# A change to a kernel

A Trainium2 kernel in raw Bass. Each change is traced through the code before it is run; then its result is given, and at the end why.

## The inputs

From the reference program:

~~~python
D_MODEL = 1024
BATCH = 1
SEQ = 1024
DEPTH = 2
CHUNK = 64
Q_BLOCK = 128
N_MIXERS = 3
EXPAND = 2
D_INNER = EXPAND * D_MODEL
N_HEADS = 16
HEAD_DIM = D_INNER // N_HEADS
MLA_Q_RANK = 256
MLA_KV_RANK = 128
MLA_NOPE_DIM = 128
MLA_ROPE_DIM = 64
MLA_V_DIM = D_INNER // N_HEADS
ROPE_BASE = 10000.0
FORGET_BIAS = 3.0
EPS = 1e-6
NEG = -1e30
kernel_name = 'hybrid_stickbreak_mla_forgetting_trunk'
_drawn_inputs = setup_inputs
def setup_inputs(seed: int = 0) -> dict:
    key = jax.random.key(seed)
    ks = iter(jax.random.split(key, 32))
    def w(shape):
        return jax.random.normal(next(ks), shape, jnp.float32) * shape[0] ** -0.5
    def gain(n):
        return 1.0 + 0.02 * jax.random.normal(next(ks), (n,), jnp.float32)
    x = jax.random.normal(next(ks), (BATCH, SEQ, D_MODEL), jnp.float32)
    offsets = jax.random.randint(next(ks), (BATCH,), 0, 64) * CHUNK
    positions = (offsets[:, None] + jnp.arange(SEQ)[None, :]).astype(jnp.int32)
    mla_in = MLA_Q_RANK + MLA_KV_RANK + MLA_ROPE_DIM + D_INNER
    return {
        'x': x,
        'positions': positions,
        'ln0': gain(D_MODEL),
        'w_in0': w((D_MODEL, 4 * D_INNER)),
        'w_out0': w((D_INNER, D_MODEL)),
        'ln1': gain(D_MODEL),
        'w_in1': w((D_MODEL, mla_in)),
        'q_norm1': gain(MLA_Q_RANK),
        'w_qb1': w((MLA_Q_RANK, N_HEADS * (MLA_NOPE_DIM + MLA_ROPE_DIM))),
        'kv_norm1': gain(MLA_KV_RANK),
        'w_kvb1': w((MLA_KV_RANK, N_HEADS * (MLA_NOPE_DIM + MLA_V_DIM))),
        'w_out1': w((D_INNER, D_MODEL)),
        'ln2': gain(D_MODEL),
        'w_in2': w((D_MODEL, 4 * D_INNER + N_HEADS)),
        'b_f2': FORGET_BIAS + 0.1 * jax.random.normal(next(ks), (N_HEADS,), jnp.float32),
        'w_out2': w((D_INNER, D_MODEL)),
        'ln3': gain(D_MODEL),
        'w_in3': w((D_MODEL, 4 * D_INNER)),
        'w_out3': w((D_INNER, D_MODEL)),
        'final_norm': gain(D_MODEL),
    }
def setup_inputs(seed=0):
    import zlib
    import numpy as np
    out = dict(_drawn_inputs(seed))
    spreads = {}
    factors = {'ln0': 4.897, 'ln1': 8.0, 'q_norm1': 8.0, 'kv_norm1': 8.0, 'final_norm': 2.836}
    for name, (base, spread) in spreads.items():
        noise = np.random.default_rng([zlib.crc32(name.encode()), seed]).standard_normal(out[name].shape)
        drawn = base * np.exp(spread * noise) if base else spread * noise
        out[name] = __import__('jax').numpy.asarray(drawn.astype(out[name].dtype))
    for name, factor in factors.items():
        out[name] = (out[name] * factor).astype(out[name].dtype)
    return out
~~~

## The kernel

This version passes the check below. Parts that the changes do not touch are left out, as marked.

~~~python
from contextlib import ExitStack
import concourse.bass as bass
from concourse import mybir
F32 = mybir.dt.float32
F32R = mybir.dt.float32r
I32 = mybir.dt.int32
ALU = mybir.AluOpType
ACT = mybir.ActivationFunctionType
AX_X = mybir.AxisListType.X
P = 128
BANK = 512
D = 1024
TOK = 1024
KT = D // P
TT = TOK // P
HEADS = 16
HD = 128
D_INNER = HEADS * HD
HALVES = TOK // BANK
QG = BANK // P
CHUNK = 64
Q_RANK, KV_RANK, ROPE = 256, 128, 64
QKT = Q_RANK // P
HALF_ROPE = ROPE // 2
LAT = Q_RANK + KV_RANK + ROPE
# ... lines 26 to 30 left out
def at_least(eng, sem, value):
    if isinstance(value, int) and value <= 0:
        return
    eng.wait_ge(sem, value)
def settled(eng, value):
    return value if isinstance(value, int) else eng.snap(value)
def products(w_hi, w_lo, x_hi, x_lo):
    return ((w_lo, x_hi), (w_hi, x_lo), (w_hi, x_hi))
class Chip:
    def __init__(self, nc, ctx, tag):
        self.nc, self.ctx, self.tag = nc, ctx, tag
    def sb(self, name, shape, dt=F32, side=None):
        return self.ctx.enter_context(self.nc.sbuf_tensor(f"{self.tag}_{name}", shape, dt,
                                                          side=side))
    def psum(self, name, shape):
        return self.ctx.enter_context(self.nc.psum_tensor(f"{self.tag}_{name}", shape, F32))
    def sem(self, name):
        return self.ctx.enter_context(self.nc.semaphore(f"{self.tag}_{name}"))
def build_constants(nc, c, outer):
    ident = outer.sb("ident", [P, P])
    strict = outer.sb("strict", [P, P])
    zero = outer.sb("zero", [P, 1])
# ... lines 53 to 69 left out
def split_on_pool(pool, raw, hi, lo, zero, done, before):
    zeros = zero[:].broadcast_to([P, raw.shape[1]]) if len(raw.shape) == 2 else \
        zero[:].unsqueeze(2).broadcast_to([P, raw.shape[1], raw.shape[2]])
    pool.tensor_tensor(hi, raw, zeros, ALU.add).then_inc(done, 1)
    pool.wait_ge(done, 2 * before + 1)
    pool.tensor_tensor(lo, raw, hi.bitcast(F32), ALU.subtract).then_inc(done, 1)
class StickWeights:
    UNITS = 4
    KEY, VAL, QRY, GATE = range(UNITS)
    PART = {QRY: 0, KEY: 1, VAL: 2, GATE: 3}
    SLOT = {KEY: 0, VAL: 1, QRY: 2, GATE: 1}
    def __init__(self, c, w_in):
        self.raw = c.sb("w_raw", [P, 2, KT, P])
        self.hi = c.sb("w_hi", [P, 3, KT, P], F32R)
        self.lo = c.sb("w_lo", [P, 3, KT, P], F32R)
# ... lines 85 to 99 left out
class LatentWeights:
    CHUNK = 2
# ... lines 102 to 104 left out
        self.hi, self.lo = (hold.sb(n, [P, KT, LAT], F32R, side="right") for n in ("wl_hi", "wl_lo"))
# ... lines 106 to 108 left out
        self.rows = w_in.rearrange("(k p) n -> p k n", p=P)
# ... lines 110 to 116 left out
        tiles = slice(n * self.CHUNK, (n + 1) * self.CHUNK)
# ... lines 118 to 122 left out
        self.hi, self.lo = (c.sb(n, [P, QKT + 1, P], F32R) for n in ("ws_hi", "ws_lo"))
# ... lines 124 to 165 left out
        c.sem(n) for n in ("gain_in", "squared", "var_done", "root_done", "linked", "scaled",
                           "turned", "hi_done", "lo_done"))
# ... lines 168 to 231 left out
def build_stick_heads(nc, c, weights, ident, strict, zero, hT_hi, hT_lo, og,
                      og_out, og_dram, operands):
    KEY, VAL, QRY, GATE = weights.KEY, weights.VAL, weights.QRY, weights.GATE
    UNITS, SLOT = weights.UNITS, weights.SLOT
# ... lines 236 to 242 left out
    k_hi, k_lo = c.sb("k_hi", [P, 2 * TOK], F32R), c.sb("k_lo", [P, 2 * TOK], F32R)
    v_cols = c.sb("v_cols", [P, TOK])
    v_hi, v_lo = c.sb("v_hi", [P, TT, HD], F32R), c.sb("v_lo", [P, TT, HD], F32R)
# ... lines 246 to 254 left out
    pv = c.psum("pv", [P, BANK])
    (proj_done, proj_hi, proj_free, z_done, masked, skip_done, take_done, scan_done, w_done,
     wT_done, wT_hi_done, wT_lo_done, vT_done, vT_hi_done, vT_lo_done, pv_done, og_done) = (c.sem(n) for n in (
         "proj_done", "proj_hi", "proj_free", "z_done", "masked",
         "skip_done", "take_done",
         "scan_done", "w_done", "wT_done", "wT_hi_done", "wT_lo_done", "vT_done", "vT_hi_done",
         "vT_lo_done", "pv_done", "og_done"))
    def half_cols(half):
        return slice(half * BANK, (half + 1) * BANK)
# ... lines 264 to 273 left out
    with nc.Block() as block:
# ... lines 275 to 293 left out
        def _(pool):
            def split(j, u):
                before, j0 = {GATE: (VAL, j), VAL: (GATE, j - 1)}.get(u, (u, j - 1))
# ... lines 297 to 303 left out
        def _(pe):
            def project(j, v):
# ... lines 306 to 310 left out
                for kt in range(KT):
                    for n, (w, h) in enumerate(products(w_hi, w_lo, hT_hi, hT_lo)):
                        mm = pe.matmul(pj[:, v % 2, :], w[:, SLOT[u], kt, :],
# ... lines 314 to 316 left out
            def scores(i, s):
# ... lines 318 to 321 left out
                queries = slice(s * P, (s + 1) * P)
                for c0 in range(0, n_keys, BANK):
                    width = min(BANK, n_keys - c0)
                    for n, (q, k) in enumerate(products(q_hi, q_lo, k_hi, k_lo)):
                        mm = pe.matmul(z[:, c0:c0 + width], q[:, queries],
# ... lines 327 to 329 left out
            def turn_weights(i, s):
                pe.wait_ge(w_done, TT * i + s + 1)
                at_least(pe, wT_lo_done, TT * i + s)
                for kb in range(s + 1):
                    mm = pe.transpose(wT[:, kb, :], take[:, s % 2, kb * P:(kb + 1) * P], ident[:])
                mm.then_inc(wT_done, 1)
            def turn_values(i, half):
                pe.wait_ge(proj_free, PROJ * i + (STEP_OF[VAL, half] + 1))
                at_least(pe, vT_lo_done, HALVES * i + half)
                for b in range(QG):
                    t = half * QG + b
                    mm = pe.transpose(vT[:, b, :], v_cols[:, t * P:(t + 1) * P], ident[:])
                mm.then_inc(vT_done, 1)
            def mix(i, group):
# ... lines 344 to 347 left out
                for kb in range(blocks):
                    q0 = max(kb - QG * group, 0) * P
                    for n, (v, w) in enumerate(products(v_hi, v_lo, wT_hi, wT_lo)):
                        mm = pe.matmul(pv[:, q0:BANK], v[:, kb, :], w[:, kb, q0:BANK],
# ... lines 352 to 371 left out
        def _(act):
            def project_hi(j, v):
# ... lines 374 to 377 left out
                bank = pj[:, v % 2, :]
# ... lines 379 to 417 left out
        def _(dve):
            def project_lo(j, v):
                u, half = PLAN[v]
                bank = pj[:, v % 2, :]
# ... lines 422 to 453 left out
            def values_lo(i, half):
                tiles = slice(half * QG, (half + 1) * QG)
                dve.wait_ge(vT_hi_done, HALVES * i + half + 1)
                dve.tensor_tensor(v_lo[:, tiles, :], vT[:], v_hi[:, tiles, :].bitcast(F32),
                                  ALU.subtract).then_inc(vT_lo_done, 1)
            def weights_lo(i, s):
                q0 = (s % QG) * P
                dve.wait_ge(wT_hi_done, TT * i + s + 1)
                dve.tensor_tensor(wT_lo[:, 0:s + 1, q0:q0 + P], wT[:, 0:s + 1, :],
                                  wT_hi[:, 0:s + 1, q0:q0 + P].bitcast(F32),
                                  ALU.subtract).then_inc(wT_lo_done, 1)
            def gated(i, group):
                dve.wait_ge(pv_done, HALVES * i + group + 1)
                at_least(dve, og_out[group], 16 * i)
                dve.tensor_tensor(og[:, group, :], pv[:],
                                  gate[:, bass.ds((i % 2) * TOK + group * BANK, BANK)],
                                  ALU.mult).then_inc(og_done, 1)
# ... lines 471 to 486 left out
def build_out(nc, c, operands, og_out, x_dram, gain_dram, x_save=None, ident=None,
              zero=None, hT_hi=None, hT_lo=None, latent=None, out_dram=None):
# ... lines 489 to 493 left out
    else:
        gain = c.sb("gain", [P, KT])
        xn = c.sb("xn", [P, TT, D])
        turned, hT_hi_done, hT_lo_done = (c.sem(n) for n in ("turned", "hT_hi_done",
# ... lines 498 to 504 left out
    (x_in, hi_done, og_lo_done, w_lo_done, mm_done, added, saved, gain_in, squared, var_done,
     root_done, linked, normed) = (
        c.sem(n) for n in ("x_in", "hi_done", "og_lo_done", "w_lo_done", "mm_done", "added",
                           "saved", "gain_in", "squared", "var_done", "root_done", "linked",
                           "normed"))
    BANKS = 2 * QG
# ... lines 511 to 516 left out
    def heads(eng, half, work, under=None):
# ... lines 518 to 534 left out
    with nc.Block() as block:
        @block.sync
        def _(sp):
# ... lines 538 to 542 left out
            def load_x(t):
                sp.dma_start(x_sb[:, bass.ds(t, 1), :].rearrange("p a n -> p (a n)"),
                             x_dram[bass.ds(t * P, P), :]).then_inc(x_in, 16)
# ... lines 546 to 558 left out
            for group in range(HALVES):
                sp.wait_ge(og_out[group], 16 * HEADS)
# ... lines 561 to 579 left out
        def _(pool):
            def work(n, slot, half):
                pool.wait_ge(hi_done, 2 * n + 1)
                slot_free(pool, n, half)
                pool.tensor_tensor(w_lo[:, slot, :], w_raw[slot][:],
                                   w_hi[:, slot, :].bitcast(F32), ALU.subtract).then_inc(w_lo_done, 1)
# ... lines 586 to 598 left out
        def _(act):
            def work(n, slot, half):
                act.wait_ge(raw_in[slot], n * 16 + (32 - slot * 16))
                slot_free(act, n, half)
                act.activation(w_hi[:, slot, :], w_raw[slot][:], ACT.Copy).then_inc(hi_done, 1)
                act.activation(og_hi[:, slot, :], og_raw[slot][:], ACT.Copy).then_inc(hi_done, 1)
# ... lines 605 to 613 left out
            def under(t, k):
                if k == 0:
                    t = settled(act, t)
                    act.wait_ge(added, BANKS)
                    act.activation(squares(t), x_sb[:, bass.ds(t, 1), :]
                                   .rearrange("p a n -> p (a n)"), ACT.Square,
                                   accum_out=sq_sum[:, bass.ds(t, 1)]).then_inc(squared, 1)
# ... lines 621 to 643 left out
        def _(dve):
            def work(n, slot, half):
                dve.wait_ge(hi_done, 2 * n + 2)
                slot_free(dve, n, half)
                dve.tensor_tensor(og_lo[:, slot, :], og_raw[slot][:],
                                  og_hi[:, slot, :].bitcast(F32), ALU.subtract).then_inc(og_lo_done, 1)
# ... lines 650 to 678 left out
            def scale(t):
                rows = x_sb[:, bass.ds(t, 1), :].rearrange("p a n -> p (a n)")
# ... lines 681 to 683 left out
                else:
                    dve.tensor_scalar(xn[:, bass.ds(t, 1), :].rearrange("p a n -> p (a n)"), rows,
                                      rstd[:, bass.ds(t, 1)], None, ALU.mult).then_inc(normed, 1)
            dve.wait_ge(hi_done, 1)
            dve.tensor_tensor(w_lo[:, 0, :], w_raw[0][:], w_hi[:, 0, :].bitcast(F32),
                              ALU.subtract).then_inc(w_lo_done, 1)
# ... lines 690 to 709 left out
            if not final:
                for n, (half, kt) in enumerate(GROUPS):
                    dve.wait_ge(hT_hi_done, n + 1)
                    cols = slice(half * BANK, (half + 1) * BANK)
                    dve.scalar_tensor_tensor(hT_lo[:, kt, cols], y[:, n % BANKS, :],
                                             gain[:, kt:kt + 1], hT_hi[:, kt, cols].bitcast(F32),
                                             ALU.mult, ALU.subtract).then_inc(hT_lo_done, 1)
# ... lines 717 to 719 left out
        def _(pe):
            def work(n, slot, half):
# ... lines 722 to 725 left out
                for b in range(QG):
                    for col in range(2):
                        if first and half:
                            pe.wait_ge(added, 2 * b + col + 1)
                        for k, (o, w) in enumerate(products(og_hi, og_lo, w_hi, w_lo)):
                            mm = pe.matmul(y[:, 2 * b + col, :], o[:, slot, b * P:(b + 1) * P],
                                           w[:, slot, col * BANK:(col + 1) * BANK],
                                           start=(first and k == 0), stop=(last and k == 2))
                        if last:
                            mm.then_inc(mm_done, 1)
                if not last:
                    mm.then_inc(mm_done, 1)
# ... lines 738 to 741 left out
            if not final:
                for n, (half, kt) in enumerate(GROUPS):
# ... lines 744 to 749 left out
                    for q in range(QG):
                        mm = pe.transpose(y[:, n % BANKS, q * P:(q + 1) * P],
                                          xn[:, half * QG + q, kt * P:(kt + 1) * P], ident[:])
                    mm.then_inc(turned, 1)
def build_latents(nc, c, latent, small, zero, positions, inv_freq, q_norm, kv_norm, w_qb, ident, hT_hi, hT_lo,
# ... lines 755 to 780 left out
    (in_wr, in_small, in_gain, wr_done, mm_done, lat_done, squared,
     var_done, root_done, linked, scaled, angles, trig, turned, hi_done, lo_done, rotated_k,
     q_mm, q_mul, q_rot, pooled) = (c.sem(n) for n in (
# ... lines 784 to 786 left out
    q_out = [c.sem(f"q_out{s}") for s in range(OUT_SLOTS)]
# ... lines 788 to 799 left out
    KEY_BANKS = 4
    def stat(half, kind, b=None):
        c0 = (half * 2 + kind) * QG
        return slice(c0, c0 + QG) if b is None else slice(c0 + b, c0 + b + 1)
    with nc.Block() as block:
# ... lines 805 to 828 left out
        def _(pool):
            for k in range(QKT):
                pool.wait_ge(wr_done, k + 1)
                pool.tensor_tensor(wr_lo[:, k, :, :], wr_raw[:],
                                   wr_hi[:, k, :, :].bitcast(F32), ALU.subtract).then_inc(pooled, 1)
            small.split(pool, 0, zero)
            pool.wait_ge(turned, K_TURNS)
            for n in range(len(UNITS)):
# ... lines 837 to 840 left out
                pool.tensor_tensor(qr[:, out, :, 0, :], qc[:, s, :, 0, :], qs[:, s, :, 1, :],
                                   ALU.subtract).then_inc(q_rot, 1)
# ... lines 843 to 845 left out
        def _(pe):
            for t in range(TT):
                at_least(pe, squared, 2 * (t - KEY_BANKS + 1))
                for kt in range(KT):
                    for n, (h, w) in enumerate(products(hT_hi, hT_lo, wl_hi, wl_lo)):
                        mm = pe.matmul(banks[:, t % KEY_BANKS, 0:LAT], h[:, kt, t * P:(t + 1) * P],
                                       w[:, kt, :], start=(kt == 0 and n == 0),
                                       stop=(kt == KT - 1 and n == 2))
                mm.then_inc(mm_done, 1)
            def turn(n):
# ... lines 856 to 864 left out
                for b in range(QG):
# ... lines 866 to 868 left out
                    mm = pe.transpose(banks[:, n % KEY_BANKS, b * P:(b + 1) * P], src, ident[:])
                mm.then_inc(turned, 1)
            def unit(n):
# ... lines 872 to 876 left out
                for k in range(QKT):
                    for m, (h, w) in enumerate(products(qn_hi, qn_lo, wr_hi, wr_lo)):
                        mm = pe.matmul(banks[:, KEY_BANKS + n % 4, :], h[:, k, t * P:(t + 1) * P],
# ... lines 880 to 882 left out
                mm.then_inc(q_mm, 1)
# ... lines 884 to 886 left out
        def _(act):
# ... lines 888 to 891 left out
            for half in range(HALVES):
                for b in range(QG):
                    t = half * QG + b
                    act.wait_ge(mm_done, t + 1)
                    bank = banks[:, t % KEY_BANKS, :]
                    act.activation(lat[:, t, :], bank[:, 0:LAT], ACT.Copy).then_inc(lat_done, 1)
# ... lines 898 to 912 left out
            for n, (u, half) in enumerate(TURNS):
# ... lines 914 to 917 left out
                bank = banks[:, n % KEY_BANKS, :]
# ... lines 919 to 926 left out
        def _(dve):
# ... lines 928 to 981 left out
            def rotate_key(half):
# ... lines 983 to 988 left out
                for a in range(2):
                    dve.tensor_tensor(kr[:, ts, a, 0:HALF_ROPE], kc[:, ts, 0, :], ks[:, ts, 1, :],
                                      ALU.subtract).then_inc(rotated_k, 1)
                    dve.tensor_tensor(kr[:, ts, a, HALF_ROPE:ROPE], ks[:, ts, 0, :],
                                      kc[:, ts, 1, :], ALU.add).then_inc(rotated_k, 1)
            def turn(n):
# ... lines 995 to 997 left out
                bank = banks[:, n % KEY_BANKS, :]
                if u < QKT:
                    ins = dve.scalar_tensor_tensor(qn_lo[:, u, cols], bank, gain[:, u:u + 1],
                                                   qn_hi[:, u, cols].bitcast(F32), ALU.mult,
                                                   ALU.subtract)
                elif u < LAT_T:
                    ins = dve.scalar_tensor_tensor(kvn_lo[:, cols], bank, gain[:, u:u + 1],
                                                   kvn_hi[:, cols].bitcast(F32), ALU.mult,
                                                   ALU.subtract)
                else:
                    ins = dve.tensor_tensor(kr_lo[:, cols], bank, kr_hi[:, cols].bitcast(F32),
                                            ALU.subtract)
                ins.then_inc(lo_done, 1)
            def unit(n):
# ... lines 1012 to 1016 left out
                at_least(dve, q_rot, 2 * (n - SLOTS + 1))
# ... lines 1018 to 1032 left out
def build_mla_heads(nc, c, w_in, ws, w_kvb, ident, zero, hT_hi, hT_lo, qn_hi, qn_lo,
                    kvn_hi, kvn_lo, kr_hi, kr_lo, qr_dram, og, og_out, og_dram, operands):
# ... lines 1035 to 1039 left out
    assert ROPE_STACK == P
    wg_raw = c.sb("wg_raw", [P, 3, P])
    wg_hi, wg_lo = c.sb("wg_hi", [P, KT, P], F32R), c.sb("wg_lo", [P, KT, P], F32R)
    ws_hi, ws_lo = ws.hi, ws.lo
    wv_raw = c.sb("wv_raw", [P, HD])
    wv_hi, wv_lo = c.sb("wv_hi", [P, HD], F32R), c.sb("wv_lo", [P, HD], F32R)
# ... lines 1046 to 1053 stand in the diff
    top, neg_top, total, inverse = (c.sb(n, [P, TT]) for n in ("top", "neg_top", "total",
                                                               "inverse"))
    z = c.psum("z", [P, TOK])
    pT = c.psum("pT", [P, TT, P])
    small = c.psum("small", [P, 2, BANK])
    pv = c.psum("pv", [P, BANK])
# ... lines 1060 to 1079 stand in the diff
        return [(i + 1, s + AHEAD - TT)] if proj else []
    def first_bank(s):
        return s % 2 if s < QG else 0
    def blocks_before(i, s):
        return TT * i + (max(s - 1, 0) if s < QG else s)
    def prob_cols(s):
        c0 = BANK if 2 <= s < QG else 0
        return slice(c0, c0 + (s + 1) * P)
    def half_cols(half):
        return slice(half * BANK, (half + 1) * BANK)
# ... lines 1090 to 1095 left out
    with nc.Block() as block:
        @block.sync
        def _(sp):
            def load_gate(j, n):
                k0, count = CHUNKS[n]
                at_least(sp, w_split, 2 * (G_PARTS * j + n))
                sp.dma_start(wg_raw[:, 0:count, :],
                             w_cols[:, k0:k0 + count, bass.ds(j * HD + LAT, HD)])\
                    .then_inc(wg_in, 16)
            def load_values(j):
                at_least(sp, wv_split, 2 * j)
                sp.dma_start(wv_raw[:], w_kvb[:, bass.ds(j * (NOPE + HD) + NOPE, HD)])\
                    .then_inc(wv_in, 16)
            def load_rotated(j):
                if not (isinstance(j, int) and j == 0):
                    sp.wait_ge(small_mm, use(j - 2, R1))
                src = qr_rows[:, :, bass.ds(j * ROPE, ROPE)]
                for a in range(2):
                    sp.dma_start(qr_in[:, :, a, :], src).then_inc(qr_loaded, 16)
            def store(i, group):
                i = settled(sp, i)
                sp.wait_ge(og_done, HALVES * i + group + 1)
# ... lines 1118 to 1124 stand in the diff
                load_gate(j, 1)
                load_gate(j, 2)
# ... lines 1127 to 1132 stand in the diff
            load(0, True)
            with sp.Fori(1, HEADS - 1) as j:
                load(j, True)
            load(HEADS - 1, False)
            sp.wait_ge(og_out[0], 16)
            operands.load(sp, 0, 0, 0)
            store(HEADS - 1, 0)
            store(HEADS - 1, 1)
        @block.gpsimd
        def _(pool):
            def split_small(j):
# ... lines 1144 to 1153 stand in the diff
                    if not (isinstance(j, int) and j == 0):
                        pool.wait_ge(g_mm, HALVES * G_PARTS * (j - 1) + G_PARTS + n + 1)
                    split_on_pool(pool, wg_raw[:, 0:count, :], wg_hi[:, k0:k0 + count, :],
# ... lines 1157 to 1162 stand in the diff
            splits(HEADS - 1, False)
        @block.tensor
        def _(pe):
            def small_bank(i, n):
                at_least(pe, small_free, use(i, n) - 2)
                return small[:, n % 2, :]
            def keys(i, half):
                bank = small_bank(i, (K0, K1)[half])
                for m, (w, x) in enumerate(products(ws_hi, ws_lo, kvn_hi, kvn_lo)):
                    mm = pe.matmul(bank, w[:, QKT, :], x[:, half_cols(half)],
                                   start=(m == 0), stop=(m == 2))
                mm.then_inc(small_mm, 1)
            def queries(i, half):
                if half == 0:
                    pe.wait_ge(ws.split_done, 2 * i + 4)
                bank = small_bank(i, (Q0, Q1)[half])
                for k in range(QKT):
                    for m, (w, x) in enumerate(products(ws_hi, ws_lo, qn_hi, qn_lo)):
                        mm = pe.matmul(bank, w[:, k, :], x[:, k, half_cols(half)],
                                       start=(k == 0 and m == 0), stop=(k == QKT - 1 and m == 2))
                mm.then_inc(small_mm, 1)
            def rotated(i, half):
                if half == 0:
                    pe.wait_ge(qr_loaded, 32 * i + 64)
                bank = small_bank(i, (R0, R1)[half])
                for b in range(QG):
                    mm = pe.transpose(bank[:, b * P:(b + 1) * P],
# ... lines 1190 to 1205 stand in the diff
                    pe.wait_ge(w_split, 2 * (G_PARTS * i + n + 1))
                if n == 0:
                    at_least(pe, g_done, HALVES * i + half)
                for kt in range(k0, k0 + count):
                    for k, (w, h) in enumerate(products(wg_hi, wg_lo, hT_hi, hT_lo)):
                        mm = pe.matmul(g[:], w[:, kt, :], h[:, kt, half_cols(half)],
# ... lines 1212 to 1217 stand in the diff
                n_keys = (s + 1) * P
                rows = slice(s * P, (s + 1) * P)
                z0 = first_bank(s) * BANK
                for c0 in range(0, n_keys, BANK):
                    width = min(BANK, n_keys - c0)
# ... lines 1223 to 1234 stand in the diff
                c0 = prob_cols(s).start
                for kb in range(s + 1):
                    mm = pe.transpose(pT[:, b0 + kb, :],
                                      prob[:, s % 2, c0 + kb * P:c0 + (kb + 1) * P], ident[:])
# ... lines 1239 to 1256 stand in the diff
                    if first:
                        scores(i, AHEAD)
                        if not (isinstance(i, int) and i == 0):
                            mix(i - 1, 1)
                    if attend:
# ... lines 1262 to 1286 stand in the diff
                    out = qr[:, half_cols(half)]
                act.activation(out, small[:, n % 2, :], ACT.Copy).then_inc(small_hi, 1)
            def exps(i, s):
                n_keys = (s + 1) * P
                z0 = first_bank(s) * BANK
                act.wait_ge(neg_done, TT * i + s + 1)
                at_least(act, pT_done, TT * i + (min(s - 1, 0) if s < QG else s - 1))
                act.activation(prob[:, s % 2, prob_cols(s)], z[:, z0:z0 + n_keys], ACT.Exp,
                               bias=neg_top[:, s:s + 1], scale=MLA_SCALE,
                               accum_out=total[:, s:s + 1]).then_inc(exp_done, 1)
            def probs_hi(i, s):
                act.wait_ge(pT_done, TT * i + s + 1)
                q0 = (s % QG) * P
# ... lines 1300 to 1305 stand in the diff
                act.activation(gate[:, half, :], g[:], ACT.Tanh, scale=0.5).then_inc(g_tanh, 1)
            def step(i, attend, proj):
# ... lines 1308 to 1324 stand in the diff
                dve.wait_ge(small_hi, use(i, n))
# ... lines 1326 to 1337 stand in the diff
                    hi = lo = qr[ROPE:P, half_cols(half)]
                    src = small[ROPE:P, n % 2, :]
                dve.tensor_tensor(lo, src, hi.bitcast(F32), ALU.subtract).then_inc(small_free, 1)
            def maxima(i, s):
                n_keys = (s + 1) * P
# ... lines 1343 to 1351 left out
            def normalise(i, s):
                p = prob[:, s % 2, prob_cols(s)]
                dve.wait_ge(exp_done, TT * i + s + 1)
                dve.reciprocal(inverse[:, s:s + 1], total[:, s:s + 1]).then_inc(inv_done, 1)
                dve.wait_ge(inv_done, TT * i + s + 1)
                dve.tensor_scalar(p, p, inverse[:, s:s + 1], None, ALU.mult).then_inc(p_done, 1)
            def probs_lo(i, s):
                q0 = (s % QG) * P
                b0 = first_bank(s) * QG
                dve.wait_ge(pT_hi_done, TT * i + s + 1)
                dve.tensor_tensor(pT_lo[:, 0:s + 1, q0:q0 + P], pT[:, b0:b0 + s + 1, :],
                                  pT_hi[:, 0:s + 1, q0:q0 + P].bitcast(F32),
                                  ALU.subtract).then_inc(pT_lo_done, 1)
            def silu(i, half):
# ... lines 1366 to 1371 stand in the diff
                dve.wait_ge(g_done, HALVES * i + group + 1)
                dve.scalar_tensor_tensor(og[:, group, :], pv[:], 0.5, gate[:, group, :], ALU.mult,
                                         ALU.mult).then_inc(og_done, 1)
            def step(i, attend, proj):
                for s in range(TT):
                    before = not (isinstance(i, int) and i <= 0)
                    if attend:
                        if s + 1 < TT:
                            normalise(i, s + 1)
                        if s == QG:
# ... lines 1382 to 1403 stand in the diff
    og_dram = nc.dram_tensor("og_scratch", [HEADS, HD, TOK], F32, kind="Internal").ap()
    x1_dram = nc.dram_tensor("x1_scratch", [TOK, D], F32, kind="Internal").ap()
    qr_dram = nc.dram_tensor("qr_scratch", [TOK, HEADS * ROPE], F32, kind="Internal").ap()
    x_rows = x.rearrange("b t d -> (b t) d")
    out_rows = out.rearrange("b t d -> (b t) d")
    with ExitStack() as whole:
        shared = Chip(nc, whole, "all")
        with ExitStack() as ctx:
            ident, strict, zero = build_constants(nc, Chip(nc, ctx, "const"), shared)
        og = shared.sb("og", [P, HALVES, BANK])
        og_out = [[shared.sem(f"og_out{n}_{half}") for half in range(HALVES)] for n in range(2)]
        slot = (shared.sb("w_raw0", [P, D]), shared.sb("og_raw0", [P, BANK]))
        operands = [OutOperands(shared, n, slot, w, og_dram) for n, w in enumerate((w_out0, w_out1))]
        with ExitStack() as layer:
            h = Chip(nc, layer, "h0")
            hT_hi, hT_lo = h.sb("hT_hi", [P, KT, TOK], F32R), h.sb("hT_lo", [P, KT, TOK], F32R)
            weights = StickWeights(h, w_in0)
            with ExitStack() as ctx:
                build_norm(nc, Chip(nc, ctx, "norm0"), x_rows, ln0, ident, zero, hT_hi, hT_lo,
                           weights)
            with ExitStack() as ctx:
                build_stick_heads(nc, Chip(nc, ctx, "stick"), weights, ident, strict, zero,
                                  hT_hi, hT_lo, og, og_out[0], og_dram, operands[0])
        with ExitStack() as layer:
            h = Chip(nc, layer, "h1")
            hT_hi, hT_lo = h.sb("hT_hi", [P, KT, TOK], F32R), h.sb("hT_lo", [P, KT, TOK], F32R)
            with ExitStack() as until_latents:
                hold = Chip(nc, until_latents, "lat_w")
                with ExitStack() as ctx:
                    c = Chip(nc, ctx, "out0")
                    latent = LatentWeights(hold, c, w_in1)
                    build_out(nc, c, operands[0], og_out[0], x_rows, ln1, x_save=x1_dram,
                              ident=ident, zero=zero, hT_hi=hT_hi, hT_lo=hT_lo, latent=latent)
                qn_hi, qn_lo = (h.sb(n, [P, QKT, TOK], F32R) for n in ("qn_hi", "qn_lo"))
                kvn_hi, kvn_lo = (h.sb(n, [P, TOK], F32R) for n in ("kvn_hi", "kvn_lo"))
                kr_hi, kr_lo = (h.sb(n, [P, TOK], F32R) for n in ("kr_hi", "kr_lo"))
                ws = SmallWeights(h, w_qb1, w_kvb1)
                with ExitStack() as ctx:
                    build_latents(nc, Chip(nc, ctx, "lat"), latent, ws, zero, positions, inv_freq,
                                  q_norm1, kv_norm1, w_qb1, ident, hT_hi, hT_lo, qn_hi, qn_lo,
                                  kvn_hi, kvn_lo, kr_hi, kr_lo, qr_dram)
            with ExitStack() as ctx:
                build_mla_heads(nc, Chip(nc, ctx, "mla"), w_in1, ws, w_kvb1, ident, zero,
# ... lines 1447 to 1468 left out
~~~

## The check

Each version is built for the chip and then run in the instruction-level simulator with its race detector on. The run must end, and the outputs must be finite and agree with the reference within bounds. A version can fail by a data race, a semaphore race, a deadlock, NaN or inf, wrong values, a read of memory that it has not written, or a refusal by the build. The simulator fills memory that was never written with NaN and refuses most reads of bytes that still belong to an earlier tile. The race detector takes semaphore waits and drains, with what follows from them, as order. Queue order serves between TensorE's matmuls and transposes, except in the row-tile case below; on another engine it does not order a compute instruction's write after an earlier compute instruction's read, whatever the distance. It also counts as data races, when nothing orders them, two engines on one PSUM bank and 32-partition quadrant, reads included; two matmuls from different row tiles of one tiling mode into one bank and quadrant; and two Pool instructions in which different Q7 cores both read or both write the same 16 partitions, the cores being counted from each operand's start partition. A wait on an engine's compute instruction covers its earlier compute instructions. Most reads of SBUF or PSUM bytes last written under another tensor's name are refused, padding included.

## Change 1, to the kernel above

~~~diff
--- before.py
+++ after.py
@@ -1046,8 +1046,9 @@
     qr_in = c.sb("qr_in", [P, TT, 2, ROPE])
     qr = c.sb("qr", [P, TOK], F32R)
     q_hi, q_lo = c.sb("q_hi", [P, TOK], F32R), c.sb("q_lo", [P, TOK], F32R)
-    k_hi, k_lo = c.sb("k_hi", [P, 2 * TOK], F32R), c.sb("k_lo", [P, 2 * TOK], F32R)
-    v_hi, v_lo = c.sb("v_hi", [P, TT, HD], F32R), c.sb("v_lo", [P, TT, HD], F32R)
+    k_hi, k_lo = c.sb("k_hi", [P, TOK], F32R), c.sb("k_lo", [P, TOK], F32R)
+    lt_hi, lt_lo = c.sb("lt_hi", [P, TT, KV_RANK], F32R), c.sb("lt_lo", [P, TT, KV_RANK], F32R)
+    u_hi, u_lo = c.sb("u_hi", [P, BANK], F32R), c.sb("u_lo", [P, BANK], F32R)
     gate = c.sb("gate", [P, HALVES, BANK])
     prob = c.sb("prob", [P, 2, TOK])
     pT_hi, pT_lo = c.sb("pT_hi", [P, TT, BANK], F32R), c.sb("pT_lo", [P, TT, BANK], F32R)
@@ -1060,20 +1061,21 @@
     g = c.psum("g", [P, BANK])
     (wg_in, wv_in, qr_loaded, w_split, wv_split, g_mm, g_tanh, g_done, small_mm, small_hi,
      small_free, z_done, masked, top_done, neg_done, exp_done, inv_done, p_done, pT_done, pT_hi_done,
-     pT_lo_done, pv_done, og_done) = (c.sem(n) for n in (
+     pT_lo_done, mixed, u_hi_done, u_lo_done, pv_done, og_done, lt_turned, lt_hi_done,
+     lt_lo_done) = (c.sem(n) for n in (
          "wg_in", "wv_in", "qr_loaded", "w_split", "wv_split", "g_mm", "g_tanh", "g_done",
          "small_mm", "small_hi", "small_free", "z_done", "masked", "top_done", "neg_done", "exp_done",
-         "inv_done", "p_done", "pT_done", "pT_hi_done", "pT_lo_done", "pv_done", "og_done"))
+         "inv_done", "p_done", "pT_done", "pT_hi_done", "pT_lo_done", "mixed",
+         "u_hi_done", "u_lo_done", "pv_done", "og_done", "lt_turned", "lt_hi_done",
+         "lt_lo_done"))
     w_cols = w_in.rearrange("(k p) n -> p k n", p=P)
     qr_rows = qr_dram.rearrange("(t p) n -> p t n", p=P)
-    USES = V0, V1, Q0, K0, R0, K1, Q1, R1 = range(8)
-    HALF = {V0: 0, V1: 1, Q0: 0, K0: 0, R0: 0, K1: 1, Q1: 1, R1: 1}
+    USES = Q0, R0, K0, K1, Q1, R1 = range(6)
+    HALF = {Q0: 0, K0: 0, R0: 0, K1: 1, Q1: 1, R1: 1}
     BEFORE = {6: (K1,)}
-    AFTER = {1: (V0,), 2: (V1,), 3: (Q0,), 4: (K0, R0), 7: (Q1, R1)}
-    def small_uses(table, s, attend, proj):
-        return [n for n in table.get(s, ()) if (attend if n in (V0, V1) else proj)]
+    AFTER = {3: (Q0,), 4: (R0,), 5: (K0,), 7: (Q1, R1)}
     def use(i, n):
-        return i * len(USES) + (len(USES) - 2 + n + 1)
+        return (i + 1) * len(USES) + n + 1
     def ahead(i, s, attend, proj):
         if s + AHEAD < TT:
             return [(i, s + AHEAD)] if attend else []
@@ -1118,7 +1120,6 @@
                 dst = og_dram[bass.ds(i, 1), :, half_cols(group)].rearrange("h p n -> (h p) n")
                 sp.dma_start(dst, og[:, group, :]).then_inc(og_out[group], 16)
             def load(j, more):
-                load_values(j)
                 load_gate(j, 0)
                 if not (isinstance(j, int) and j == 0):
                     store(j - 1, 0)
@@ -1127,6 +1128,7 @@
                 if more:
                     ws.load(sp, j + 1)
                     load_rotated(j + 1)
+                load_values(j)
                 if not (isinstance(j, int) and j == 0):
                     store(j - 1, 1)
             load_rotated(0)
@@ -1144,10 +1146,6 @@
                 pool.wait_ge(small_mm, use(j - 2, Q1))
                 ws.split(pool, j, zero)
             def splits(j, more):
-                pool.wait_ge(wv_in, 16 * j + 16)
-                if not (isinstance(j, int) and j == 0):
-                    pool.wait_ge(small_mm, use(j - 1, V1))
-                split_on_pool(pool, wv_raw[:], wv_hi[:], wv_lo[:], zero, wv_split, j)
                 for n, (k0, count) in enumerate(CHUNKS):
                     m = G_PARTS * j + n
                     pool.wait_ge(wg_in, 16 * m + 16)
@@ -1157,6 +1155,9 @@
                                   wg_lo[:, k0:k0 + count, :], zero, w_split, m)
                 if more:
                     split_small(j + 1)
+                pool.wait_ge(wv_in, 16 * j + 16)
+                at_least(pool, pv_done, HALVES * j)
+                split_on_pool(pool, wv_raw[:], wv_hi[:], wv_lo[:], zero, wv_split, j)
             splits(0, True)
             with pool.Fori(1, HEADS - 1) as j:
                 splits(j, True)
@@ -1190,16 +1191,6 @@
                                       qr_in[:, half * QG + b, :, :].rearrange("p a r -> p (a r)"),
                                       ident[:])
                 mm.then_inc(small_mm, 1)
-            def values(i, half):
-                if half == 0:
-                    pe.wait_ge(wv_split, 2 * i + 2)
-                bank = small_bank(i, (V0, V1)[half])
-                for b in range(QG):
-                    rows = slice((half * QG + b) * P, (half * QG + b + 1) * P)
-                    for m, (x, w) in enumerate(products(kvn_hi, kvn_lo, wv_hi, wv_lo)):
-                        mm = pe.matmul(bank[:, b * P:(b + 1) * P], x[:, rows], w[:],
-                                       start=(m == 0), stop=(m == 2))
-                mm.then_inc(small_mm, 1)
             def gates(i, half, n):
                 k0, count = CHUNKS[n]
                 if half == 0:
@@ -1212,6 +1203,8 @@
                                        start=(kt == 0 and k == 0), stop=(kt == KT - 1 and k == 2))
                 mm.then_inc(g_mm, 1)
             def scores(i, s):
+                if isinstance(i, int) and i == 0 and s == 0:
+                    pe.wait_ge(lt_lo_done, 1)
                 if s % QG == 0:
                     pe.wait_ge(small_free, use(i - 1, (R0, R1)[s // QG]))
                 at_least(pe, exp_done, blocks_before(i, s))
@@ -1223,12 +1216,14 @@
                     out = z[:, z0 + c0:z0 + c0 + width]
                     pe.matmul(out, qr[:, rows], kr_lo[:, c0:c0 + width], start=True, stop=False)
                     for q, k in products(q_hi, q_lo, k_hi, k_lo):
-                        pe.matmul(out, q[:, rows], k[:, bass.ds((i % 2) * TOK + c0, width)],
+                        pe.matmul(out, q[:, rows], k[:, c0:c0 + width],
                                   start=False, stop=False)
                     mm = pe.matmul(out, qr[:, rows], kr_hi[:, c0:c0 + width], start=False,
                                    stop=True)
                 mm.then_inc(z_done, 1)
             def turn_probs(i, s):
+                if isinstance(i, int) and i == 0 and s == 0:
+                    pe.wait_ge(lt_hi_done, 1)
                 pe.wait_ge(p_done, TT * i + s + 1)
                 at_least(pe, pT_lo_done, blocks_before(i, s))
                 b0 = first_bank(s) * QG
@@ -1239,18 +1234,23 @@
                 mm.then_inc(pT_done, 1)
             def mix(i, group):
                 pe.wait_ge(pT_lo_done, TT * i + QG * (group + 1))
-                pe.wait_ge(small_free, use(i, (V0, V1)[group]))
                 at_least(pe, og_done, HALVES * i + group)
                 blocks = QG * (group + 1)
                 for kb in range(blocks):
                     q0 = max(kb - QG * group, 0) * P
-                    for n, (v, w) in enumerate(products(v_hi, v_lo, pT_hi, pT_lo)):
+                    for n, (v, w) in enumerate(products(lt_hi, lt_lo, pT_hi, pT_lo)):
                         mm = pe.matmul(pv[:, q0:BANK], v[:, kb, :], w[:, kb, q0:BANK],
                                        start=(kb == 0 and n == 0),
                                        stop=(kb == blocks - 1 and n == 2))
+                mm.then_inc(mixed, 1)
+            def output(i, group):
+                if group == 0:
+                    pe.wait_ge(wv_split, 2 * i + 2)
+                pe.wait_ge(u_lo_done, HALVES * i + group + 1)
+                for n, (w, u) in enumerate(products(wv_hi, wv_lo, u_hi, u_lo)):
+                    mm = pe.matmul(pv[:], w[:], u[:], start=(n == 0), stop=(n == 2))
                 mm.then_inc(pv_done, 1)
-            PRODUCT = {V0: values, V1: values, Q0: queries, Q1: queries, K0: keys, K1: keys,
-                       R0: rotated, R1: rotated}
+            PRODUCT = {Q0: queries, Q1: queries, K0: keys, K1: keys, R0: rotated, R1: rotated}
             def step(i, attend, proj):
                 for s in range(TT):
                     first = attend and s == 0
@@ -1262,25 +1262,35 @@
                         if s == QG:
                             mix(i, 0)
                         turn_probs(i, s)
-                    for n in small_uses(BEFORE, s, attend, proj):
+                    for n in BEFORE.get(s, ()) if proj else ():
                         PRODUCT[n](i, HALF[n])
                     for head, block_ in ahead(i, s, attend, proj) if not first else ():
                         scores(head, block_)
-                    for n in small_uses(AFTER, s, attend, proj):
+                    for n in AFTER.get(s, ()) if proj else ():
                         PRODUCT[n](i, HALF[n])
+                    if s == 1 and attend and not (isinstance(i, int) and i == 0):
+                        output(i - 1, 1)
+                    if s == QG + 1 and attend:
+                        output(i, 0)
                     if attend and s in GATE_PART:
                         gates(i, *GATE_PART[s])
+            for t in range(TT):
+                mm = pe.transpose(pT[:, t, :], kvn_hi[:, t * P:(t + 1) * P].bitcast(F32), ident[:])
+            mm.then_inc(lt_turned, 1)
+            for t in range(TT):
+                mm = pe.transpose(z[:, t * P:(t + 1) * P],
+                                  kvn_lo[:, t * P:(t + 1) * P].bitcast(F32), ident[:])
+            mm.then_inc(lt_turned, 1)
             iterations(pe, step)
             mix(HEADS - 1, 1)
+            output(HEADS - 1, 1)
         @block.scalar
         def _(act):
             def evacuate(i, n):
                 act.wait_ge(small_mm, use(i, n))
                 half = HALF[n]
                 if n in (K0, K1):
-                    out = k_hi[:, bass.ds(((i + 1) % 2) * TOK + half * BANK, BANK)]
-                elif n in (V0, V1):
-                    out = v_hi[:, half * QG:(half + 1) * QG, :].rearrange("p t d -> p (t d)")
+                    out = k_hi[:, half_cols(half)]
                 elif n in (Q0, Q1):
                     out = q_hi[:, half_cols(half)]
                 else:
@@ -1300,6 +1310,10 @@
                 b0 = first_bank(s) * QG
                 act.activation(pT_hi[:, 0:s + 1, q0:q0 + P], pT[:, b0:b0 + s + 1, :],
                                ACT.Copy).then_inc(pT_hi_done, 1)
+            def mixed_hi(i, group):
+                act.wait_ge(mixed, HALVES * i + group + 1)
+                at_least(act, pv_done, HALVES * i + group)
+                act.activation(u_hi[:], pv[:], ACT.Copy).then_inc(u_hi_done, 1)
             def gate_tanh(i, half):
                 act.wait_ge(g_mm, G_PARTS * (HALVES * i + half + 1))
                 at_least(act, og_done, HALVES * (i - 1) + half + 1)
@@ -1308,17 +1322,27 @@
                 for s in range(TT):
                     if attend and s == 0:
                         exps(i, AHEAD)
+                        if not (isinstance(i, int) and i == 0):
+                            mixed_hi(i - 1, 1)
+                    if attend and s == QG:
+                        mixed_hi(i, 0)
                     if attend:
                         probs_hi(i, s)
-                    for n in small_uses(BEFORE, s, attend, proj):
+                    for n in BEFORE.get(s, ()) if proj else ():
                         evacuate(i, n)
+                    if proj and s == QG + 1:
+                        evacuate(i, K0)
                     for head, block_ in ahead(i, s, attend, proj) if s else ():
                         exps(head, block_)
-                    for n in small_uses(AFTER, s, attend, proj):
-                        evacuate(i, n)
+                    for n in AFTER.get(s, ()) if proj else ():
+                        if n != K0:
+                            evacuate(i, n)
                     if attend and s in GATE_PART and GATE_PART[s][1] == G_PARTS - 1:
                         gate_tanh(i, GATE_PART[s][0])
+            act.wait_ge(lt_turned, 1)
+            act.activation(lt_hi[:], pT[:], ACT.Copy).then_inc(lt_hi_done, 1)
             iterations(act, step)
+            mixed_hi(HEADS - 1, 1)
         @block.vector
         def _(dve):
             def evacuate(i, n):
@@ -1326,12 +1350,7 @@
                 half = HALF[n]
                 src = small[:, n % 2, :]
                 if n in (K0, K1):
-                    cols = bass.ds(((i + 1) % 2) * TOK + half * BANK, BANK)
-                    hi, lo = k_hi[:, cols], k_lo[:, cols]
-                elif n in (V0, V1):
-                    tiles = slice(half * QG, (half + 1) * QG)
-                    hi = v_hi[:, tiles, :].rearrange("p t d -> p (t d)")
-                    lo = v_lo[:, tiles, :].rearrange("p t d -> p (t d)")
+                    hi, lo = k_hi[:, half_cols(half)], k_lo[:, half_cols(half)]
                 elif n in (Q0, Q1):
                     hi, lo = q_hi[:, half_cols(half)], q_lo[:, half_cols(half)]
                 else:
@@ -1366,6 +1385,10 @@
                 dve.wait_ge(g_tanh, HALVES * i + half + 1)
                 dve.scalar_tensor_tensor(gate[:, half, :], gate[:, half, :], 1.0, g[:], ALU.add,
                                          ALU.mult).then_inc(g_done, 1)
+            def mixed_lo(i, group):
+                dve.wait_ge(u_hi_done, HALVES * i + group + 1)
+                dve.tensor_tensor(u_lo[:], pv[:], u_hi[:].bitcast(F32),
+                                  ALU.subtract).then_inc(u_lo_done, 1)
             def gated(i, group):
                 dve.wait_ge(pv_done, HALVES * i + group + 1)
                 at_least(dve, og_out[group], 16 * i)
@@ -1382,22 +1405,29 @@
                             silu(i, 0)
                         if s == TT - 1:
                             silu(i, 1)
-                        if s == 1 and before:
-                            gated(i - 1, 1)
                         if s == 0:
                             maxima(i, AHEAD)
+                            if before:
+                                mixed_lo(i - 1, 1)
+                        if s == QG:
+                            mixed_lo(i, 0)
                         probs_lo(i, s)
                     if proj and s == TT - 1:
                         normalise(i + 1, 0)
-                    for n in small_uses(BEFORE, s, attend, proj):
+                    for n in BEFORE.get(s, ()) if proj else ():
                         evacuate(i, n)
                     for head, block_ in ahead(i, s, attend, proj) if s else ():
                         maxima(head, block_)
-                    for n in small_uses(AFTER, s, attend, proj):
+                    for n in AFTER.get(s, ()) if proj else ():
                         evacuate(i, n)
+                    if attend and s == 1 and before:
+                        gated(i - 1, 1)
                     if attend and s == QG + 1:
                         gated(i, 0)
+            dve.wait_ge(lt_turned, 2)
+            dve.tensor_copy(lt_lo[:].rearrange("p t r -> p (t r)"), z[:]).then_inc(lt_lo_done, 1)
             iterations(dve, step)
+            mixed_lo(HEADS - 1, 1)
             gated(HEADS - 1, 1)
 def build(nc, x, positions, ln0, w_in0, w_out0, ln1, w_in1, q_norm1, w_qb1, kv_norm1, w_kvb1,
           w_out1, final_norm, inv_freq, out):
~~~

### Trace

1. The hunks, in order:
   - Buffers: `k_hi/k_lo` shrink from `[P, 2*TOK]` to `[P, TOK]`. `v_hi/v_lo` go; `lt_hi/lt_lo` `[P, 8, 128]` and `u_hi/u_lo` `[P, 512]` arrive.
   - Semaphores: `mixed`, `u_hi_done`, `u_lo_done`, `lt_turned`, `lt_hi_done`, `lt_lo_done` are new.
   - Numbering: `USES` becomes Q0, R0, K0, K1, Q1, R1 = 0..5; `use(i, n)` becomes `(i+1)*6 + n + 1`. AFTER moves R0 to s=4 and K0 to s=5.
   - SP: `load_values(j)` moves late. Pool: the value split moves last, behind `pv_done`.
   - PE: `values` goes; `scores` gains a `lt_lo_done` wait and single-buffered keys; `turn_probs` gains a `lt_hi_done` wait; `mix` uses `lt`; `output` and the 16 opening transposes into `pT` and `z` are new.
   - ACT: K index, `mixed_hi`, K0 evacuated before the ahead `exps` at s=5, copy of `pT` to `lt_hi`.
   - DVE: K index, `mixed_lo`, `gated(i-1, 1)` later, copy of `z` to `lt_lo`.

2. Space. Per partition, k gives back 2*4096 = 8192 bytes and v 8192 bytes; `lt` takes 8192 and `u` 4096. The total falls by 4096 bytes. PSUM is unchanged.

3. Opening transposes. Eight 128-column blocks fill both `pT` banks, then both `z` banks. ACT waits `lt_turned` 1 and reads `pT`; DVE waits 2 and reads `z`. The first `turn_probs(0, 0)` waits `lt_hi_done` 1 before rewriting `pT`. The first `scores(0, 0)` waits `lt_lo_done` 1 before rewriting `z`. `mix(0, 0)` reads `lt` after both waits. The operands are fp32 views of written `kvn`, and the copies read PSUM from ACT and DVE, which have ports to it. This closes.

4. New chain through `pv`, with i=0, group 0. `mix` increments `mixed` to 1; `mixed_hi` waits 1 and increments `u_hi_done` to 1; `mixed_lo` waits 1, reads `pv`, and increments `u_lo_done` to 1. `output(0, 0)` waits 1, rewrites `pv`, and increments `pv_done` to 1; `gated` waits 1 and increments `og_done` to 1. Group 1: `mix(0, 1)` waits `og_done` 1, and `mixed_hi` waits `pv_done` 1, so `u_hi` was read. DVE rewrites `u_lo` after `u_hi_done` 2, which follows that same `pv_done` 1. ACT and DVE never read the bank together. For i=14, group 1, the `mixed` wait is 30, the thirtieth mix. The tail waits 32. This closes.

5. Could the value weights deadlock? Pool waits `pv_done` 2j, the second output of head j-1, issued by PE at s=1 of head j. `output(j, 0)` at s=5 needs `wv_split` 2j+2. Nothing in PE steps s=0 and s=1 waits on `wv_split` 2j+2. SP loads with `wv_split` at 2j, already reached in head j-1. `load_rotated(j+1)` ahead of it needs `small_mm` at `use(j-1, R1)`, which belongs to step j-1. No cycle.

6. Single-buffered keys, overwriting side. Lines 1079-1080 give the ahead block as s+AHEAD; the AHEAD constant itself is left out. The code starts head i with `scores(i, AHEAD)`, and `maxima`/`exps` match. With AHEAD 2, `scores(i, 7)` is issued at s=5, before `keys(i, 0)` in AFTER[5]. ACT and DVE write `k_hi/k_lo` only after `small_mm` reaches `use(i, K0)`; the Trainium skill's TensorE page has matmuls completing in program order, so the old reads are finished. ACT waits K0 before `exps(i, 7)`, but PE needs only `exps(i, 6)` for `scores(i, 7)`, so no cycle appears. The overwrite is safe.

7. Single-buffered keys, reading side. Which wait puts the new head's first score after the K0 evacuation? The line is `pe.wait_ge(small_free, use(i - 1, (R0, R1)[s // QG]))`. For `scores(0, 0)` it waits `use(-1, R0)` = 0*6 + 1 + 1 = 2. DVE increments `small_free` in its step order: Q0 at s=3 gives 1, R0 at s=4 gives 2, K0 at s=5 gives 3, K1 gives 4. Value 2 therefore stands before K0 is evacuated. In the earlier numbering K0 was 3 and R0 was 4, so the R0 wait included K0; the new order reverses that.

8. Does another PE wait cover K0 in step(-1)? `keys(-1, 0)` itself needs `small_free` 3-2 = 1. `keys(-1, 1)`, BEFORE[6], needs 4-2 = 2. With AHEAD 2, `scores(0, 0)` follows: `lt_lo_done` 1 is a DVE copy from before the loop; `small_free` is 2; `exp_done` is `blocks_before(0, 0)` = 0, so `at_least` returns at once. attend is False, so no `turn_probs`, `output` or `gates` wait occurs. PE then reads `k_hi[:, 0:128]` and `k_lo[:, 0:128]`. ACT writes `k_hi[:, 0:512]` after `small_mm` 3, and DVE writes `k_lo[:, 0:512]` after `small_hi` 3. Neither write is ordered with the read. If AHEAD were 1, the scores would move to s=7 before Q1, whose bank wait is the first to demand 3; the hole remains.

9. Does the early ACT evacuation close it for later heads? For i=3, `scores(4, 0)` waits `exp_done` 32, that is `exps(3, 7)`. ACT evacuated K0 before that, so `k_hi` is ordered. On DVE, `maxima(3, 7)` comes before `evacuate(3, K0)` in s=5, so `neg_done` and hence `exp_done` 32 do not include the `k_lo` write. `turn_probs(3, 6)` waits `p_done` 31, from `normalise(3, 6)` at the start of DVE's s=5, and `pT_lo_done` 30, from `probs_lo(3, 5)`; both precede the K0 evacuation. `small_free` is waited at 26, while K0 gives 27. The `k_lo` hole repeats for every later head.

10. Second half: `scores(i, 4)` waits `use(i-1, R1)`, the last of six, which includes K1, Q1 and K0. `q_hi` half 0 (n=0) and `qr` (n=1) are covered by the R0 wait. Only K0 is missed.

11. Weighing. Space, opening transposes, `pv` chain and weight loads close. The unordered K0 write against the read in `scores(0, 0)` is present on every schedule as a missing order, and in the opening step it hits both `k_hi` and `k_lo`. Timing might also let unwritten or stale keys be read, but the race detector should report the missing order first. The forecast is a data race on the key buffers.

Verdict before the run: it fails with a data race (chance of passing: 5 in 100).

### Result

The version failed with a data race.

~~~text
RaceCondition: Single-core race (core 0)
WRITE(mla_k_hi) without proper synchronization with prior op READ(mla_k_hi) which is PE instruction #6178, but this WRITE is only synchronized with PE instructions through #6173.
Prior Instruction I-4618 :  PE Matmult out=[dt.float32@mla_z_set:[[1024, 128], [1, 128]]] in=[dt.float32r@mla_k_hi_set:[[1024, 128], [1, 128]], dt.float32r@mla_q_lo_set:[[1024, 128], [1, 128]]] start_tensor_calc=False stop_tensor_calc=False tile_size=(128, 128) tile_position=(0, 0) 
Current Instruction I-5455 : ACT Activation wait:S[mla_small_mm]>=3 out=[dt.float32r@mla_k_hi_set:[[1024, 128], [1, 512]]] in=[dt.float32@mla_small_set:[[1024, 128], [1, 512]], 0, 1, 0] func=ActivationFunctionType.Copy  update:S[mla_small_hi]++1
~~~

## Trying a fix

Trace steps 7 and 8 found it: `small_mm` >= 3 is `use(-1, K0)`, ordering the ACT write I-5455 through PE #6173 only. #6178 is the `q_lo`-`k_hi` matmul of `scores(0, 0)`. The first-half wait must name K0, covering `k_lo` (step 9); R1 already comes last.

~~~diff
--- before.py
+++ after.py
@@ -1207,5 +1207,5 @@
                     pe.wait_ge(lt_lo_done, 1)
                 if s % QG == 0:
-                    pe.wait_ge(small_free, use(i - 1, (R0, R1)[s // QG]))
+                    pe.wait_ge(small_free, use(i - 1, (K0, R1)[s // QG]))
                 at_least(pe, exp_done, blocks_before(i, s))
                 n_keys = (s + 1) * P
~~~

`scores(0, 0)` now waits `small_free` 3, which DVE raises after both key writes and which includes Q0 and R0. Later heads gain the same order. A cycle is the new risk: PE issues `keys(i, 0)` at s=5 before this wait at s=6, and neither engine's evacuation needs the waiting scores. Space is unchanged. A fault hidden in the new `pv` chain remains possible, though its counts close on recounting. Chance of passing: 90 in 100.

The patched version passed the check.

The run confirms that waiting for K0 removes the reported race and that no other fault stops the check; the patched version was not run on a chip. The patch cures the fault: the wait of 3 orders the `k_hi` and `k_lo` writes before the first-half scores, and is no stronger than the read needs. It gives up no part of the change. The forecast's "at s=6" rests on AHEAD being 2, a left-out constant.

## Why change 1 failed

The deciding rule, from the code and the message, is that PE may read the keys only after a wait that includes their evacuation. DVE's increment for K0 follows ACT's, so one wait covers both writes. Before the change K0 was evacuated ahead of R0, so the R0 wait included it. A chip is exposed too: the Trainium skill's overview says engines run independently and unsynchronised access is a real hazard, so scores could use unwritten or stale keys (not run).

The trace in hindsight. The forecast was right. Step 7 decided it, with 2 against 3; step 8 named the pair that the message reports. Step 1 is false in "AFTER moves R0 to s=4": R0 already stood there in `4: (K0, R0)`, and only K0 moved, to 5. AHEAD 2, assumed in steps 6 and 8 from a left-out constant, fits the message, as does the initial head -1 of step 8, which also lies in left-out lines. Step 9's `k_lo` hole for later heads was not reported; its values 32, 31, 30, 26 and 27 recount correctly, but the gate schedule is left out. The patched version waits for `use(i - 1, K0)`, so it lacks this hole. Its pass also supports the closings of steps 3 to 6 in the simulator.

To carry over. When buffer uses counted by one semaphore are reordered, recompute its waits as numbers and check that each operand's last write, on every engine that writes it, is still covered by some wait ahead of the read.
